# A change to a kernel

A Trainium2 kernel in raw Bass. Each change is traced through the code before it is run; then its result is given, and at the end why.

## The inputs

From the reference program:

~~~python
D_MODEL = 1024
BATCH = 1
SEQ = 512
DEPTH = 2
N_A_LAYERS = DEPTH // 2
N_B_LAYERS = DEPTH - N_A_LAYERS
CONV_WIDTH = 3
N_HEADS = 16
HEAD_DIM = D_MODEL // N_HEADS
N_KV_HEADS = 4
GQA_GROUP = N_HEADS // N_KV_HEADS
CMP_BLOCK = 32
CMP_STRIDE = 16
CMP_HIDDEN = 4 * HEAD_DIM
SEL_BLOCK = 64
SEL_TOP = 16
WINDOW = 512
Q_BLOCK = 128
N_EXPERTS = 16
N_GROUPS = 4
EXPERTS_PER_GROUP = N_EXPERTS // N_GROUPS
TOP_K = 2
D_FF_EXPERT = D_MODEL // 2
ALPHA = (2 * DEPTH) ** 0.25
BETA = (8 * DEPTH) ** -0.25
LN_EPS = 1e-5
NEG = -1e30
FORCE = 1e9
kernel_name = "hybrid_shortconv_nsa_yoco_moe"
_drawn_inputs = setup_inputs
def setup_inputs(seed: int = 0) -> dict:
    key = jax.random.key(seed)
    ks = jax.random.split(key, 24)
    f32 = jnp.float32
    D = D_MODEL
    nrm = lambda k, shape, s: jax.random.normal(k, shape, f32) * s
    gate_pattern = jnp.repeat(jnp.array([0.0, 0.0, 1.0, 0.0, 0.0, 1.0], f32), D)
    return {
        "x": nrm(ks[0], (BATCH, SEQ, D), 1.0),
        "c": nrm(ks[1], (BATCH, D), 1.0),
        "ada_w": nrm(ks[2], (DEPTH, D, 6 * D), 0.1 * D ** -0.5),
        "ada_b": gate_pattern[None, :] + nrm(ks[3], (DEPTH, 6 * D), 0.02),
        "ln_g": 1.0 + nrm(ks[4], (DEPTH, 2, D), 0.02),
        "ln_b": nrm(ks[5], (DEPTH, 2, D), 0.02),
        "conv_w_in": nrm(ks[6], (N_A_LAYERS, D, 3 * D), D ** -0.5),
        "conv_w": nrm(ks[7], (N_A_LAYERS, CONV_WIDTH, D), CONV_WIDTH ** -0.5),
        "conv_b": nrm(ks[8], (N_A_LAYERS, D), 0.02),
        "conv_w_out": nrm(ks[9], (N_A_LAYERS, D, D), BETA * D ** -0.5),
        "w_kv": nrm(ks[10], (D, 6 * N_KV_HEADS * HEAD_DIM), D ** -0.5),
        "cmp_pe": nrm(ks[11], (2, CMP_BLOCK, HEAD_DIM), 0.02),
        "cmp_w1": nrm(ks[12], (2, CMP_BLOCK * HEAD_DIM, CMP_HIDDEN), (CMP_BLOCK * HEAD_DIM) ** -0.5),
        "cmp_b1": nrm(ks[13], (2, CMP_HIDDEN), 0.02),
        "cmp_w2": nrm(ks[14], (2, CMP_HIDDEN, HEAD_DIM), CMP_HIDDEN ** -0.5),
        "cmp_b2": nrm(ks[15], (2, HEAD_DIM), 0.02),
        "w_qg": nrm(ks[16], (N_B_LAYERS, D, N_HEADS * HEAD_DIM + 3 * N_HEADS), D ** -0.5),
        "b_g": nrm(ks[17], (N_B_LAYERS, 3 * N_HEADS), 0.02),
        "w_o": nrm(ks[18], (N_B_LAYERS, N_HEADS * HEAD_DIM, D), BETA * (N_HEADS * HEAD_DIM) ** -0.5),
        "router_w": nrm(ks[19], (D, N_EXPERTS), D ** -0.5),
        "router_bias": nrm(ks[20], (N_EXPERTS,), 0.01),
        "w_gu": nrm(ks[21], (DEPTH, N_EXPERTS, D, 2 * D_FF_EXPERT), D ** -0.5),
        "w_down": nrm(ks[22], (DEPTH, N_EXPERTS, D_FF_EXPERT, D), BETA * D_FF_EXPERT ** -0.5),
    }
def setup_inputs(seed=0):
    import zlib
    import numpy as np
    out = dict(_drawn_inputs(seed))
    spreads = {}
    factors = {'cmp_pe': 13.681, 'cmp_b1': 5.288, 'cmp_b2': 4.704, 'b_g': 26.675}
    for name, (base, spread) in spreads.items():
        noise = np.random.default_rng([zlib.crc32(name.encode()), seed]).standard_normal(out[name].shape)
        drawn = base * np.exp(spread * noise) if base else spread * noise
        out[name] = __import__('jax').numpy.asarray(drawn.astype(out[name].dtype))
    for name, factor in factors.items():
        out[name] = (out[name] * factor).astype(out[name].dtype)
    return out
~~~

## The kernel

This version passes the check below. Parts that the changes do not touch are left out, as marked.

~~~python
from contextlib import ExitStack
import concourse.bass as bass
from concourse import mybir
F32 = mybir.dt.float32
F32R = mybir.dt.float32r
BF16 = mybir.dt.bfloat16
U32 = mybir.dt.uint32
ALU = mybir.AluOpType
ACT = mybir.ActivationFunctionType
AX_X = mybir.AxisListType.X
P = 128
BANK = 512
D = 1024
SEQ = 512
DEPTH = 2
KD = D // P
TT = SEQ // P
NH, HD, NKV = 16, 64, 4
GQA = NH // NKV
NCMP, CMP_STRIDE, CMP_BLOCK = 31, 16, 32
NE, NG, EPG, FF = 16, 4, 4, 512
# ... lines 22 to 25 left out
NRAW = 6
NSPLIT = 3
NADA = 4
CAP = 128
# ... lines 30 to 43 stand in the diff
            for i in range(2) for kh in range(2)]
    qw = [w_qg[0].rearrange("(k p) n -> p k n", p=P)[:, :, g * 2 * P:(g + 1) * 2 * P] for g in range(NKV)]
    ow = [cols4(w_o[0], kh, n * BANK) for n in range(2) for kh in range(2)]
    B_CONV = 0
    B_COUT = B_CONV + len(conv_in)
# ... lines 49 to 58 left out
    with ExitStack() as ctx:
# ... lines 60 to 64 left out
        def at(name, shape, dt, offset):
            return nc.alloc_sbuf_tensor_at(name, shape, dt, offset=offset)
# ... lines 67 to 73 left out
        class Count:
            pool = {}
            def __init__(self, name, total=0):
                if name not in Count.pool:
                    Count.pool[name] = [sem(name), 0]
                self.sem, self.base = Count.pool[name]
                Count.pool[name][1] += total
            def at(self, value):
                return self.sem, self.base + value
# ... lines 83 to 87 left out
        KB = 1024
        X0 = region(16416)
        U0 = region(32 * KB)
        V0 = region(32 * KB)
        S0 = region(40 * KB + 128)
        A0 = region(12 * KB)
        rows = at("rows", [P, 3, D], F32, A0)
        ident = new("ident", [P, P], F32)
        identb = new("identb", [P, P], BF16)
        ones_col = new("ones_col", [P, 1], F32)
# ... lines 98 to 100 left out
        small = new("small", [P, P], F32)
        silu_c = new("silu_c", [P, KD], F32)
# ... lines 103 to 110 left out
        acol = new("acol", [P, KD], F32)
        bcol = new("bcol", [P, KD], F32)
        rbias = new("rbias", [P, NE], F32)
        xt = at("xt", [P, TT, D], F32, X0)
        z = at("z", [P, 4, SEQ + 2], F32, X0)
        ct = at("ct", [P, 4, SEQ], F32, X0 + 4 * (SEQ + 2) * 4)
        u_hi = at("u_hi", [P, KD, SEQ], F32R, U0)
        u_lo = at("u_lo", [P, KD, SEQ], F32R, U0 + 16 * KB)
        u_t = at("u_t", [P, KD, SEQ], F32, U0 + 16 * KB)
        v_hi = at("v_hi", [P, KD, SEQ], F32R, V0)
        v_lo = at("v_lo", [P, KD, SEQ], F32R, V0 + 16 * KB)
        ada = at("ada", [P, NADA, D], F32, S0)
        acc = at("acc", [P, 2, D], F32, S0 + 16 * KB)
        bias0 = at("bias0", [P, D], F32, S0 + 24 * KB)
        modrow = at("modrow", [P, D], F32, S0 + 28 * KB)
# ... lines 126 to 135 stand in the diff
        hi_done, lo_done, blk_used = sem("hi_done"), sem("lo_done"), sem("blk_used")
        x_in = sem("x_in")
        small_clear, small_in, small_t, small_ready = (sem("small_clear"), sem("small_in"),
                                                       sem("small_t"), sem("small_ready"))
        silu_ready = sem("silu_ready")
        const_step, const_v = sem("const_step"), sem("const_v")
# ... lines 142 to 146 left out
        stored = sem("stored")
# ... lines 148 to 156 stand in the diff
        def row_slot(key):
            return ROW_SLOT[key[0], key[2]]
        def row_count(key):
            return sum(row_slot(k) == row_slot(key) for k in row_plan[:R[key]])
        def row(key):
            return rows[:, row_slot(key), :]
        def wait_row(eng, key):
            eng.wait_ge(row_in[row_slot(key)], 16 * (row_count(key) + 1))
        def row_free(eng, *keys):
            for key in keys:
                eng.sem_inc(row_used[row_slot(key)], 1)
        def load_block(sp, b, src):
            if b >= NRAW:
                sp.wait_ge(blk_used, b - NRAW + 1)
            sp.dma_start(shape_block(raw[:, b % NRAW, :], src), src).then_inc(raw_in[b % NRAW], 16)
        def split_hi(act, b):
            act.wait_ge(raw_in[b % NRAW], 16 * (b // NRAW + 1))
            if b >= NSPLIT:
                act.wait_ge(blk_used, b - NSPLIT + 1)
            nc.scalar.activation(w_hi[:, b % NSPLIT, :], raw[:, b % NRAW, :], ACT.Copy).then_inc(hi_done, 1)
        def split_lo(dve, b):
            dve.wait_ge(hi_done, b + 1)
            s = b % NRAW
            nc.vector.tensor_tensor(w_lo[:, s, :], raw[:, s, :], w_hi[:, b % NSPLIT, :].bitcast(F32),
                                    ALU.subtract).then_inc(lo_done, 1)
        def mm3(o, lh, ll, rh, rl, start, stop):
            nc.tensor.matmul(o, lh, rl, start=start, stop=False)
            nc.tensor.matmul(o, ll, rh, start=False, stop=False)
            return nc.tensor.matmul(o, lh, rh, start=False, stop=stop)
# ... lines 186 to 190 left out
        def small_loads(eng):
            eng.wait_ge(small_clear, 1)
            half_swap = cmp_pe.rearrange("i (a h) d -> (i a) h d", h=2)
            for dst, src in (
                    (small_rows[C_CW:C_CW + 24, :], conv_w[0].rearrange("w (k p) -> (w k) p", p=P)),
# ... lines 196 to 207 stand in the diff
            pool.wait_ge(const_step, 2)
            nc.gpsimd.affine_select(out=ident[:], in_=ident[:], compare_op=ALU.not_equal, fill=1.0, base=0,
                                    pattern=[[-1, P]], channel_multiplier=1).then_inc(const_step, 1)
# ... lines 211 to 224 left out
        class AdaPass:
            def __init__(self, j0, j1, ring, accs, bias, row_, n_ring, n_acc):
                self.j0, self.j1, self.ring, self.accs, self.bias, self.row = j0, j1, ring, accs, bias, row_
                self.n_ring, self.n_acc = n_ring, n_acc
                n = j1 - j0
                self.loaded = [Count(f"ada{j0}_in{i}", 16 * n * KD // n_ring) for i in range(n_ring)]
                self.cleared = Count("ada_cleared", n if bias is None else 1)
# ... lines 232 to 238 stand in the diff
            n = j - s.j0
# ... lines 240 to 252 left out
        def mod_store(pool, s, j):
            pool.wait_ge(*s.row_made.at(2 * (j - s.j0 + 1)))
            row_ap = s.row[0:1, (j - s.j0) % s.n_acc, :] if s.bias is None else s.row[0:1, :]
            pool.dma_start(scratch["mods"][j:j + 1, :], row_ap).then_inc(s.stored.sem, 16)
        def mod_stored(pool, j):
            s = ada_a if j < ada_a.j1 else ada_b2
            pool.wait_ge(*s.stored.at(16 * (j - s.j0 + 1 if j < ada_a.j1 else 4)))
# ... lines 260 to 274 left out
        def ada_macs(dve, s, t0, n):
            for t in range(t0, min(t0 + n, (s.j1 - s.j0) * KD)):
# ... lines 277 to 280 left out
                if k == 0:
# ... lines 282 to 287 stand in the diff
                nc.vector.scalar_tensor_tensor(out=a, in0=s.ring[:, t % s.n_ring, :], scalar=silu_c[:, k:k + 1],
                                               in1=a if k or s.bias is None else s.bias[:], op0=ALU.mult,
                                               op1=ALU.add).then_inc(s.mac.sem, 1)
        def mod_sums(pe, s, j, banks):
            n = j - s.j0
            pe.wait_ge(*s.mac.at((n + 1) * KD))
            if n >= 1:
                pe.wait_ge(*s.row_made.at(2 * n))
            for h in range(2):
                m = nc.tensor.matmul(banks[h][0:1, :], ones_col[:, 0:1],
                                     s.accs[:, n % s.n_acc, h * BANK:(h + 1) * BANK], start=True, stop=True)
            m.then_inc(s.summed.sem, 1)
        def mod_rows(act, s, j, banks):
            n = j - s.j0
            act.wait_ge(*s.summed.at(n + 1))
            if n >= 1:
                act.wait_ge(*s.stored.at(16 * n))
            dst = s.row[0:1, n % s.n_acc, :] if s.bias is None else s.row[0:1, :]
            for h in range(2):
                nc.scalar.activation(dst[:, h * BANK:(h + 1) * BANK], banks[h][0:1, :],
                                     ACT.Copy).then_inc(s.row_made.sem, 1)
        class Turn:
            def __init__(self, ready=None, banks=(4, 5, 6, 7), split=True):
                self.banks = banks
                self.ready = ready or Count("turn_ready", TT)
                self.turned = Count("turn_turned", 2 * TT)
                self.hi, self.lo = Count("turn_hi", 2 * TT), Count("turn_lo", 2 * TT * split)
        def turn_pe(pe, s, src, i):
            pe.wait_ge(*s.ready.at(i + 1))
            for h in range(2):
                n = 2 * i + h
                if n >= 4:
                    pe.wait_ge(*s.lo.at(n - 3))
                for q in range(4):
                    t = nc.tensor.transpose(bank[s.banks[n % 4]][:, q * P:(q + 1) * P],
                                            src[:, (4 * h + q) * P:(4 * h + q + 1) * P], ident[:])
                t.then_inc(s.turned.sem, 1)
        def turn_act(act, s, dst_hi, i):
            for h in range(2):
                n = 2 * i + h
                act.wait_ge(*s.turned.at(n + 1))
                nc.scalar.activation(dst_hi[:, 4 * h:4 * h + 4, i * P:(i + 1) * P],
                                     bank[s.banks[n % 4]][:].rearrange("p (k t) -> p k t", k=4),
                                     ACT.Copy).then_inc(s.hi.sem, 1)
# ... lines 332 to 370 left out
        def turn_dve(dve, s, dst_hi, dst_lo, i):
            for h in range(2):
                n = 2 * i + h
                dve.wait_ge(*s.hi.at(n + 1))
                part = (slice(None), slice(4 * h, 4 * h + 4), slice(i * P, (i + 1) * P))
                nc.vector.tensor_tensor(dst_lo[part], bank[s.banks[n % 4]][:].rearrange("p (k t) -> p k t", k=4),
                                        dst_hi[part].bitcast(F32), ALU.subtract).then_inc(s.lo.sem, 1)
# ... lines 378 to 384 left out
            m = nc.vector.scalar_tensor_tensor(out=u, in0=row(("mod", l, sc)), scalar=1.0, in1=xt[:, i, :],
                                               op0=ALU.add, op1=ALU.mult)
            link(dve, dve_n, dve_step, m)
            m = nc.vector.tensor_tensor(u, u, row(("mod", l, sh)), ALU.add).then_inc(s.ready.sem, 1)
# ... lines 389 to 430 left out
        def norm_last_dve(dve, s, i):
# ... lines 432 to 441 left out
            nc.vector.scalar_tensor_tensor(out=xt[:, i, :], in0=xt[:, i, :], scalar=ln_mv[:, i, 3:4],
# ... lines 443 to 455 stand in the diff
                    pe.wait_ge(lo_done, b + 1)
                    if kh == 0:
                        free(n)
                    wh = w_hi[:, b % NSPLIT, :].rearrange("p (k n) -> p k n", k=4)
# ... lines 460 to 462 left out
                    for i in range(TT):
                        if n == 1 and kh == 0 and i == TT - 1:
                            pe.wait_ge(*moes[0].pre.at(1))
                        for kk in range(4):
                            k = 4 * kh + kk
                            t = slice(i * P, (i + 1) * P)
                            m = mm3(bank[s.banks[4 * n + i]][:], v_hi[:, k, t], v_lo[:, k, t], wh[:, kk, :], wl[:, kk, :],
# ... lines 470 to 475 stand in the diff
                wait_row(dve, ln.gate)
            if i < TT - 1:
                dve.wait_ge(*s.mm.at((TT - 1) * n + i + 1))
# ... lines 479 to 486 left out
                                           op0=ALU.mult, op1=ALU.add).then_inc(s.res.sem, 1)
# ... lines 488 to 529 stand in the diff
                        for m in range(4):
                            conv_product(act, g, m)
# ... lines 532 to 539 stand in the diff
                            act.wait_ge(conv_z, q + 1)
                            nc.scalar.activation(ct[:, m, :], z[:, m, 2:2 + SEQ], ACT.Identity,
                                                 bias=small[:, C_CB + q:C_CB + q + 1],
                                                 scale=small[:, C_CW + 16 + q:C_CW + 17 + q]).then_inc(conv_t, 1)
                    if part == 2:
                        for m in range(4):
                            q = 4 * half + m
# ... lines 547 to 567 stand in the diff
                        conv_product(dve, g, m)
# ... lines 569 to 575 stand in the diff
                            q = 4 * half + m
# ... lines 577 to 585 left out
                if kh == 1 and part == 2:
                    for m in range(4):
                        q = 4 * half + m
# ... lines 589 to 594 stand in the diff
            split_hi(act, b0 + 2 + NSPLIT)
# ... lines 596 to 602 left out
        def front_dve(dve, s, proj, b0, times):
            l, ln = s.l, s.ln0
            split_lo(dve, b0 + NSPLIT)
            dve.wait_ge(*s.logit.at(1))
# ... lines 607 to 613 stand in the diff
            link(dve, dve_n, dve_step, nc.vector.scalar_tensor_tensor(out=bcol[:], in0=sc, scalar=1.0, in1=b,
                                                                      op0=ALU.add, op1=ALU.mult))
            nc.vector.tensor_tensor(bcol[:], bcol[:], sh, ALU.add).then_inc(s.pre.sem, 1)
            nc.vector.tensor_tensor(rws[:], rw[:], bc(acol[:], [P, KD, NE], 2), ALU.mult).then_inc(s.pre.sem, 1)
            dve.wait_ge(*s.pre.at(2))
# ... lines 619 to 633 stand in the diff
            for i in range(TT):
                proj_residual(dve, proj, ln, 0, i)
            split_lo(dve, b0 + 2 + NSPLIT)
            for i in range(TT):
# ... lines 638 to 642 left out
                if i == TT - 1:
# ... lines 644 to 656 stand in the diff
                                     scratch["mods"][mod_order.index((l, SH2)), :], ln_g[l, 0], ln_b[l, 0],
                                     ln_g[l, 1], ln_b[l, 1])):
# ... lines 659 to 665 stand in the diff
                pool.wait_ge(*s.pre.at(5))
# ... lines 667 to 692 left out
        def rnew(name, shape, dt=F32):
# ... lines 694 to 696 left out
            here = rat[0]
# ... lines 698 to 707 stand in the diff
        oh1 = rnew("oh1", [P, TT, NE])
# ... lines 709 to 724 left out
        class Moe:
# ... lines 726 to 732 stand in the diff
                self.listed, self.logit = Count("moe_listed", 3), Count("moe_logit", 2)
# ... lines 734 to 746 left out
        moes = [Moe(l) for l in range(DEPTH)]
        def bc(ap, shape, axis):
            return ap.unsqueeze(axis).to_broadcast(shape)
        def router_pe(pe, s, proj, i):
# ... lines 751 to 757 left out
            for k in range(KD):
                if k % 4 == 0:
                    pe.wait_ge(*s.turn.hi.at(2 * i + k // 4 + 1))
                m = nc.tensor.matmul(o, u_t[:, k, t], rws[:, k, :], start=False, stop=(k == KD - 1))
# ... lines 762 to 768 stand in the diff
# ... lines 769 to 774 left out
        def route_dve(dve, s):
            def go(ins):
                link(dve, dve_n, dve_step, ins)
# ... lines 778 to 783 stand in the diff
# ... lines 784 to 917 left out
        def step_load(sp, s, pair, p, first=0, last=False):
# ... lines 919 to 948 left out
        def expert_pe(pe, s, pair, p, last=False):
# ... lines 950 to 983 left out
        def expert_act(act, s, pair, p, last=False):
# ... lines 985 to 1013 left out
        def expert_dve(dve, s, pair, p, last=False):
# ... lines 1015 to 1297 left out
        HC = 2
# ... lines 1299 to 1539 left out
        SCALE = HD ** -0.5
# ... lines 1541 to 1970 left out
        def att_pool(pool):
# ... lines 1972 to 1987 left out
            pool.dma_start(vb2[:], cmp_b2[1].partition_broadcast(P)).then_inc(att_in, 16)
            pool.dma_start(bg[:], b_g[0].partition_broadcast(P)).then_inc(att_in, 16)
            pool.wait_ge(fl_made, 2)
# ... lines 1991 to 1996 stand in the diff
# ... lines 1997 to 2013 left out
            sp.wait_ge(*ada_b2.stored.at(16 * 4))
            for i in range(TT):
                sp.dma_start(xt[:, i, :], scratch["x"][i * P:(i + 1) * P, :]).then_inc(x_back, 16)
# ... lines 2017 to 2027 stand in the diff
                sp.dma_start(scratch[f"y{l}"][(NE - 1) * CAP:NE * CAP, :], x[0, 0:CAP, :]).then_inc(stored, 16)
# ... lines 2029 to 2034 left out
            for i in range(TT):
                sp.wait_ge(*norms[1, 1].done.at(i + 1))
                sp.dma_start(out[0, i * P:(i + 1) * P, :], xt[:, i, :]).then_inc(stored, 16)
            sp.wait_ge(stored, 16 * (TT + DEPTH))
# ... lines 2039 to 2068 stand in the diff
            att_act(act)
            moe_act(act, moes[1])
        @block.vector
        def _(dve):
            nc.vector.memset(small_rows[:], 0.0).then_inc(small_clear, 1)
# ... lines 2074 to 2092 stand in the diff
            front_dve(dve, moes[0], cout, B_COUT, 1)
            moe_dve(dve, moes[0])
            att_dve(dve)
# ... lines 2096 to 2112 stand in the diff
            moe_pe(pe, moes[1], wo)
# ... lines 2114 to 2126 left out
    scratch = {name: nc.dram_tensor(f"scratch_{name}", shape, F32, kind="Internal").ap() for name, shape in
               (("mods", (6 * DEPTH, D)), ("u0", (SEQ, D)), ("u1", (SEQ, D)),
                ("y0", (NE * CAP, D)), ("y1", (NE * CAP, D)), ("x", (SEQ, D)))}
# ... lines 2130 to 2132 left out
~~~

## The check

Each version is built for the chip and then run in the instruction-level simulator with its race detector on. The run must end, and the outputs must be finite and agree with the reference within bounds. A version can fail by a data race, a semaphore race, a deadlock, NaN or inf, wrong values, a read of memory that it has not written, or a refusal by the build. The simulator fills memory that was never written with NaN and refuses most reads of bytes that still belong to an earlier tile.

## Change 1, to the kernel above

~~~diff
--- before.py
+++ after.py
@@ -30,14 +30,14 @@
 LIMIT = CAP
 EBLK = 6
 SH1, SC1, G1, SH2, SC2, G2 = range(6)
-C_CW, C_CB, C_B1, C_B2, C_C, C_PE, C_PES = 0, 24, 32, 36, 37, 45, 77
+C_CW, C_CB, C_B1, C_B2, C_PE, C_PES, C_AB = 0, 24, 32, 36, 45, 77, 109
 def hybrid_trunk(nc, x, c, ada_w, ada_b, ln_g, ln_b, conv_w_in, conv_w, conv_b, conv_w_out,
                  w_kv, cmp_pe, cmp_w1, cmp_b1, cmp_w2, cmp_b2, w_qg, b_g, w_o,
                  router_w, router_bias, w_gu, w_down, out, scratch):
     def cols4(w, kh, c0):
         return w.rearrange("(k p) n -> p k n", p=P)[:, 4 * kh:4 * kh + 4, c0:c0 + BANK]
-    conv_in = [cols4(conv_w_in[0], kh, part * D + half * BANK)
-               for half in range(2) for part in (1, 2, 0) for kh in range(2)]
+    conv_order = [(0, 0), (1, 0), (0, 1), (1, 1)] + [(g, kh) for g in range(2, 6) for kh in range(2)]
+    conv_in = [cols4(conv_w_in[0], kh, (1, 2, 0)[g % 3] * D + g // 3 * BANK) for g, kh in conv_order]
     conv_out = [cols4(conv_w_out[0], kh, n * BANK) for n in range(2) for kh in range(2)]
     kv = [cols4(w_kv, kh, g * BANK) for g in range(3) for kh in range(2)]
     cmp1 = [cmp_w1[i].rearrange("(k p) n -> p k n", p=P)[:, 8 * kh:8 * kh + 8, :]
@@ -126,10 +126,12 @@
         ada2 = at("ada2", [P, NADA, D], F32, w_lo_at)
         acc2 = at("acc2", [P, 4, D], F32, X0)
         us = at("us", [P, 2, D], F32, S0 + 32 * KB)
-        arow = at("arow", [P, D], F32, S0)
-        brow = at("brow", [P, D], F32, S0 + 4 * KB)
-        mod_r = at("mod_r", [6 * KD, P], F32, S0 + 21 * KB)
-        ytmp = at("ytmp", [P, 2, BANK], F32, S0 + 17 * KB)
+        arow = at("arow", [P, D], F32, U0)
+        brow = at("brow", [P, D], F32, U0 + 4 * KB)
+        ytmp = at("ytmp", [P, 2, BANK], F32, U0 + 8 * KB)
+        mod_r = at("mod_r", [6 * KD, P], F32, U0 + 12 * KB)
+        mod_w = at("mod_w", [P, 4, 4, BANK], F32, V0)
+        c_rows = at("c_rows", [KD, P], F32, S0 + 28 * KB)
         small_rows = at("small_rows", [P, P], F32, U0)
         bank = [ctx.enter_context(nc.psum_tensor(f"bank{i}", [P, BANK], F32)) for i in range(8)]
         raw_in = [sem(f"raw_in{i}") for i in range(NRAW)]
@@ -148,9 +150,9 @@
         x_full = sem("x_full")
         row_plan = []
         for l in range(DEPTH):
-            row_plan += [("mod", l, SC1), ("mod", l, SH1), ("mod", l, SC2), ("g", l, 0), ("b", l, 0), ("mod", l, G1),
-                         ("mod", l, G2), ("g", l, 1), ("b", l, 1)]
-        ROW_SLOT = {("mod", SC1): 1, ("mod", SH1): 2, ("mod", SC2): 0, ("g", 0): 1, ("b", 0): 2, ("mod", G1): 0,
+            row_plan += [("mod", l, SC1), ("mod", l, SH1)] if l else []
+            row_plan += [("mod", l, G1), ("g", l, 0), ("b", l, 0), ("mod", l, G2), ("g", l, 1), ("b", l, 1)]
+        ROW_SLOT = {("mod", SC1): 1, ("mod", SH1): 2, ("g", 0): 1, ("b", 0): 2, ("mod", G1): 0,
                     ("mod", G2): 0, ("g", 1): 1, ("b", 1): 2}
         mod_order = [(l, v) for l in range(DEPTH) for v in (SC1, SH1, G1, SC2, SH2, G2)]
         R = {k: i for i, k in enumerate(row_plan)}
@@ -196,12 +198,14 @@
                     (small_rows[C_CB:C_CB + 8, :], conv_b[0].rearrange("(k p) -> k p", p=P)),
                     (small_rows[C_B1:C_B1 + 4, :], cmp_b1.rearrange("i (h p) -> (i h) p", p=P)),
                     (small_rows[C_B2:C_B2 + 1, 0:HD], cmp_b2[0:1, :]),
-                    (small_rows[C_C:C_C + KD, :], c[0].rearrange("(k p) -> k p", p=P)),
+                    (small_rows[C_AB:C_AB + KD, :], ada_b[0, SC1 * D:(SC1 + 1) * D].rearrange("(k p) -> k p", p=P)),
+                    (small_rows[C_AB + KD:C_AB + 2 * KD, :],
+                     ada_b[0, SH1 * D:(SH1 + 1) * D].rearrange("(k p) -> k p", p=P)),
                     (small_rows[C_PE:C_PE + 32, :], cmp_pe.rearrange("i (a h) d -> (i a) (h d)", h=2)),
                     (small_rows[C_PES:C_PES + 32, 0:HD], half_swap[:, 1, :]),
                     (small_rows[C_PES:C_PES + 32, HD:P], half_swap[:, 0, :])):
                 eng.dma_start(dst, src).then_inc(small_in, 16)
-        N_SMALL = 8
+        N_SMALL = 9
         def constants(pool):
             nc.gpsimd.memset(ident[:], 0.0).then_inc(const_step, 1)
             nc.gpsimd.memset(ones_b[:], 1.0).then_inc(const_step, 1)
@@ -232,7 +236,88 @@
                 self.bias_in, self.mac = Count(f"ada{j0}_bias_in", 16 * n), Count("ada_mac", n * KD)
                 self.summed, self.row_made, self.stored = (Count("mod_sum", n), Count("mod_row", 2 * n),
                                                            Count("mod_stored", 16 * n))
-        ada_a = AdaPass(0, 8, ada, acc, bias0, modrow, NADA, 2)
+        c_in = Count("moe_y_out0", 16)
+        x_in2 = Count("moe_u_out0", 16)
+        pro_in = [Count(f"ada8_in{i}", 32) for i in range(4)]
+        pro_mac, pro_cols, pro_col_made = Count("ada_mac", 4 * KD), Count("mod_sum", 4), Count("mod_row", 4)
+        pro_turned, pro_act, pro_lo = Count("turn_turned", KD), Count("turn_hi", 20), Count("turn_lo", KD)
+        PRO_BANK = ((3, 2), (7, 7))
+        def pro_load(sp, n):
+            h, v, part = n // 4, (SC1, SH1)[n // 2 % 2], n % 2
+            if n >= 4:
+                sp.wait_ge(*pro_mac.at(4 * (n - 3)))
+            sp.dma_start(mod_w[:, n % 4, :, :],
+                         ada_w[0, 4 * part * P:4 * (part + 1) * P, v * D + h * BANK:v * D + (h + 1) * BANK]
+                         .rearrange("(k p) n -> p k n", p=P)).then_inc(pro_in[n % 4].sem, 16)
+        def pro_macs(dve, n):
+            h, v, part = n // 4, n // 2 % 2, n % 2
+            a = acc[:, v, h * BANK:(h + 1) * BANK]
+            dve.wait_ge(*pro_in[n % 4].at(16 * (n // 4 + 1)))
+            for kk in range(4):
+                k = 4 * part + kk
+                if k == 0:
+                    m = nc.vector.tensor_scalar(a, mod_w[:, n % 4, kk, :], silu_c[:, 0:1], None, ALU.mult)
+                else:
+                    dve.wait_ge(*pro_mac.at(4 * n + kk))
+                    m = nc.vector.scalar_tensor_tensor(out=a, in0=mod_w[:, n % 4, kk, :], scalar=silu_c[:, k:k + 1],
+                                                       in1=a, op0=ALU.mult, op1=ALU.add)
+                m.then_inc(pro_mac.sem, 1)
+        def pro_cols_pe(pe, h, v):
+            pe.wait_ge(*pro_mac.at(16 + 16 if h else 8 * v + 8))
+            if h:
+                pe.wait_ge(*pro_act.at(12))
+            for q in range(4):
+                m = nc.tensor.matmul(bank[PRO_BANK[h][v]][:, 4 * v + q:4 * v + q + 1],
+                                     acc[:, v, (4 * h + q) * P:(4 * h + q + 1) * P], ones_col[:, 0:1], start=True,
+                                     stop=True)
+            m.then_inc(pro_cols.sem, 1)
+        def pro_cols_dve(dve, h, v):
+            dve.wait_ge(*pro_cols.at(4 if h else v + 1))
+            o, ks = bank[PRO_BANK[h][v]][:, 4 * v:4 * v + 4], slice(4 * h, 4 * h + 4)
+            b = small[:, C_AB + KD * v + 4 * h:C_AB + KD * v + 4 * h + 4]
+            if v == 0:
+                m = nc.vector.scalar_tensor_tensor(out=acol[:, ks], in0=o, scalar=1.0, in1=b, op0=ALU.add, op1=ALU.add)
+            else:
+                m = nc.vector.tensor_tensor(bcol[:, ks], o, b, ALU.add)
+            m.then_inc(pro_col_made.sem, 1)
+        def pro_turn_pe(pe, h):
+            if h == 0:
+                pe.wait_ge(x_in, 16)
+            else:
+                pe.wait_ge(*x_in2.at(16))
+                pe.wait_ge(*pro_act.at(4))
+            for k in range(4 * h, 4 * h + 4):
+                for i in range(TT):
+                    t = nc.tensor.transpose(bank[4 + k % 4][:, i * P:(i + 1) * P], xt[:, i, k * P:(k + 1) * P], ident[:])
+                t.then_inc(pro_turned.sem, 1)
+        def pro_copy_act(act):
+            for k in range(4, KD):
+                act.wait_ge(*pro_turned.at(k + 1))
+                nc.scalar.activation(u_t[:, k, :], bank[4 + k % 4][:], ACT.Copy).then_inc(pro_act.sem, 1)
+        def pro_scale_act(act, h):
+            act.wait_ge(*pro_col_made.at(2 * h + 1))
+            for k in range(4 * h, 4 * h + 4):
+                if h == 0:
+                    act.wait_ge(*pro_turned.at(k + 1))
+                    src = bank[4 + k % 4][:]
+                else:
+                    act.wait_ge(*pro_act.at(8 + k - 3))
+                    src = u_t[:, k, :]
+                nc.scalar.activation(u_t[:, k, :], src, ACT.Copy, scale=acol[:, k:k + 1]).then_inc(pro_act.sem, 1)
+        def pro_hi_act(act, h):
+            act.wait_ge(*pro_col_made.at(2 * h + 2))
+            for k in range(4 * h, 4 * h + 4):
+                act.wait_ge(*pro_act.at(12 * h + k % 4 + 1))
+                nc.scalar.activation(u_hi[:, k, :], u_t[:, k, :], ACT.Identity, bias=bcol[:, k:k + 1]
+                                     ).then_inc(pro_act.sem, 1)
+        def pro_lo_dve(dve, h):
+            dve.wait_ge(*pro_col_made.at(2 * h + 2))
+            for k in range(4 * h, 4 * h + 4):
+                dve.wait_ge(*pro_act.at(12 * h + 4 + k % 4 + 1))
+                nc.vector.scalar_tensor_tensor(out=u_lo[:, k, :], in0=u_t[:, k, :], scalar=bcol[:, k:k + 1],
+                                               in1=u_hi[:, k, :].bitcast(F32), op0=ALU.add, op1=ALU.subtract
+                                               ).then_inc(pro_lo.sem, 1)
+        ada_a = AdaPass(2, 8, ada, acc, bias0, modrow, NADA, 2)
         ada_b2 = AdaPass(8, 12, ada2, acc2, None, acc2, NADA, 4)
         def ada_loads(pool, s, j):
             l, v = mod_order[j]
@@ -282,6 +367,8 @@
                     dve.wait_ge(*s.bias_in.at(16 * (j + 1)))
                     if s.bias is not None and j >= s.n_acc:
                         dve.wait_ge(*s.summed.at(j - s.n_acc + 1))
+                    if s.bias is not None and j == 0:
+                        dve.wait_ge(*pro_cols.at(4))
                 if t:
                     dve.wait_ge(*s.mac.at(t))
                 a = s.accs[:, j % s.n_acc, :]
@@ -443,13 +530,13 @@
                                            in1=row(("b", s.l, s.w)), op0=ALU.mult, op1=ALU.add).then_inc(s.done.sem, 1)
         norms = {(l, w): Norm(l, w) for l in range(DEPTH) for w in range(2)}
         turn_u, turn_moe0, turn_x, turn_q, turn_moe1 = (
-            Turn(), Turn(norms[0, 0].norm, (0, 1, 2, 3), False), Turn(norms[0, 1].norm), Turn(None, (2, 3, 6, 7)),
+            None, Turn(norms[0, 0].norm, (0, 1, 2, 3), False), Turn(norms[0, 1].norm), Turn(None, (2, 3, 6, 7)),
             Turn(norms[1, 0].norm, (0, 1, 2, 7), False))
         class Proj:
             def __init__(self, tag, b0, banks):
                 self.banks = banks
                 self.b0, self.mm, self.res = b0, Count("proj_mm", 2 * (TT - 1)), Count("proj_gated", 2 * TT)
-        def proj_pe(pe, s, b0, free):
+        def proj_pe(pe, s, b0, free, between):
             for n in range(2):
                 for kh in range(2):
                     b = b0 + 2 * n + kh
@@ -470,6 +557,8 @@
                                     start=(k == 0), stop=(k == KD - 1))
                         if kh == 1 and i < TT - 1:
                             m.then_inc(s.mm.sem, 1)
+                        if n == 0 and kh == 1 and i == 1:
+                            between()
                     m.then_inc(blk_used, 1)
         def proj_residual(dve, s, ln, n, i):
             if n == 0 and i == 0:
@@ -488,42 +577,59 @@
         conv_c, conv_z, conv_t, conv_v, conv_hi, conv_lo = (sem("conv_" + n) for n in ("c", "z", "t", "v", "hi", "lo"))
         cout = Proj("cout", B_COUT, range(8))
         N_CIN = len(conv_in)
-        MACS_FIRST, MACS_SLOT = 16, 4
+        MACS = (0, 0, 6, 4, 4, 4, 6, 6, 6, 2, 2, 2)
+        SUM_AT = {5: 2, 6: 3, 8: 4, 9: 5}
+        def conv_bank(g, m):
+            return bank[4 + m if g == 1 else m]
         def conv_product(eng, g, m):
             if m < 3:
                 eng.wait_ge(conv_mm, 3 * g + m + 1)
             else:
-                eng.wait_ge(blk_used, 2 * g + 2)
+                eng.wait_ge(blk_used, conv_order.index((g, 1)) + 1)
         def conv_pe(pe):
             for b in range(N_CIN):
-                g, kh = b // 2, b % 2
-                if b >= 3 and b % 2 == 1:
-                    mod_sums(pe, ada_a, (b + 1) // 2, bank[4:6])
+                g, kh = conv_order[b]
+                if b in SUM_AT:
+                    if b == 5:
+                        pe.wait_ge(conv_z, 4)
+                    mod_sums(pe, ada_a, SUM_AT[b], bank[4:6])
                 pe.wait_ge(lo_done, b + 1)
                 wh = w_hi[:, b % NSPLIT, :].rearrange("p (k n) -> p k n", k=4)
                 wl = w_lo[:, b % NRAW, :].rearrange("p (k n) -> p k n", k=4)
                 for m in range(4):
-                    if kh == 0 and g >= 1:
-                        pe.wait_ge((conv_c, conv_z, conv_v)[(g - 1) % 3], 4 * ((g - 1) // 3) + m + 1)
+                    if kh == 0 and g >= 2:
+                        last = 0 if g == 2 else g - 1
+                        pe.wait_ge((conv_c, conv_z, conv_v)[last % 3], 4 * (last // 3) + m + 1)
+                    if g == 1 and kh == 0:
+                        pe.wait_ge(*pro_act.at(8 + m + 1))
+                        if m == 3:
+                            pe.wait_ge(*pro_col_made.at(4))
                     for kk in range(4):
                         k = 4 * kh + kk
+                        if b in (0, 2) and m == 0:
+                            pe.wait_ge(*pro_lo.at(k + 1))
                         c_ = slice(m * P, (m + 1) * P)
-                        mm = mm3(bank[m][:], wh[:, kk, c_], wl[:, kk, c_], u_hi[:, k, :], u_lo[:, k, :],
+                        mm = mm3(conv_bank(g, m)[:], wh[:, kk, c_], wl[:, kk, c_], u_hi[:, k, :], u_lo[:, k, :],
                                  start=(k == 0), stop=(k == KD - 1))
                     if kh == 1 and m < 3:
                         mm.then_inc(conv_mm, 1)
+                    if b == 0 and m == 1:
+                        pro_turn_pe(pe, 1)
+                    if b == 1 and m == 1:
+                        pro_cols_pe(pe, 1, 0)
+                        pro_cols_pe(pe, 1, 1)
                 mm.then_inc(blk_used, 1)
-            mod_sums(pe, ada_a, 7, bank[4:6])
             def free(n):
                 if n == 0:
                     pe.wait_ge(conv_v, 2 * 4)
                     pe.wait_ge(conv_lo, 2 * 4)
                 else:
-                    pe.wait_ge(*ada_a.row_made.at(16))
-            proj_pe(pe, cout, B_COUT, free)
+                    pe.wait_ge(*ada_a.row_made.at(12))
+            mod_sums(pe, ada_a, 6, bank[4:6])
+            proj_pe(pe, cout, B_COUT, free, lambda: mod_sums(pe, ada_a, 7, bank[4:6]))
         def conv_act(act):
             for b in range(N_CIN):
-                g, kh = b // 2, b % 2
+                g, kh = conv_order[b]
                 half, part = g // 3, g % 3
                 if kh == 1:
                     if part == 0:
@@ -532,8 +638,8 @@
                             if half:
                                 act.wait_ge(conv_lo, m + 1)
                             else:
-                                act.wait_ge(*turn_u.turned.at(2 * TT))
-                            nc.scalar.activation(ct[:, m, :], bank[m][:], ACT.Copy).then_inc(conv_c, 1)
+                                act.wait_ge(*pro_turned.at(KD))
+                            nc.scalar.activation(ct[:, m, :], conv_bank(g, m)[:], ACT.Copy).then_inc(conv_c, 1)
                     if part == 1:
                         for m in range(4):
                             q = 4 * half + m
@@ -547,21 +653,23 @@
                             act.wait_ge(conv_v, q + 1)
                             nc.scalar.activation(v_hi[:, q, :], ct[:, m, :], ACT.Copy).then_inc(conv_hi, 1)
                 split_hi(act, b + NSPLIT)
-                if b >= 3 and b % 2 == 1:
-                    mod_rows(act, ada_a, (b + 1) // 2, bank[4:6])
-                    mod_store(act, ada_a, (b + 1) // 2)
-            mod_rows(act, ada_a, 7, bank[4:6])
-            mod_store(act, ada_a, 7)
+                if b in SUM_AT:
+                    mod_rows(act, ada_a, SUM_AT[b], bank[4:6])
+                    mod_store(act, ada_a, SUM_AT[b])
+            for j in (6, 7):
+                mod_rows(act, ada_a, j, bank[4:6])
+                mod_store(act, ada_a, j)
         def conv_dve(dve):
             for b in range(N_CIN):
-                g, kh = b // 2, b % 2
+                g, kh = conv_order[b]
                 half, part = g // 3, g % 3
+                ada_macs(dve, ada_a, sum(MACS[:b]), MACS[b])
                 if kh == 1 and part == 1:
                     for m in range(4):
                         q = 4 * half + m
                         conv_product(dve, g, m)
                         dve.wait_ge(conv_c, q + 1)
-                        nc.vector.tensor_tensor(z[:, m, 2:2 + SEQ], ct[:, m, :], bank[m][:], ALU.mult
+                        nc.vector.tensor_tensor(z[:, m, 2:2 + SEQ], ct[:, m, :], conv_bank(g, m)[:], ALU.mult
                                                 ).then_inc(conv_z, 1)
                 if kh == 1 and part == 2:
                     for m in range(4):
@@ -569,7 +677,6 @@
                         nc.vector.tensor_tensor(ct[:, m, :], ct[:, m, :], bank[m][:], ALU.mult
                                                 ).then_inc(conv_v, 1)
                 split_lo(dve, b + NSPLIT)
-                ada_macs(dve, ada_a, MACS_FIRST + MACS_SLOT * b, MACS_SLOT)
                 if kh == 1 and part == 1:
                     for tap in (1, 0):
                         for m in range(4):
@@ -589,6 +696,7 @@
                         dve.wait_ge(conv_hi, q + 1)
                         nc.vector.tensor_tensor(v_lo[:, q, :], ct[:, m, :], v_hi[:, q, :].bitcast(F32),
                                                 ALU.subtract).then_inc(conv_lo, 1)
+            ada_macs(dve, ada_a, sum(MACS), 6 * KD - sum(MACS))
         def front_act(act, s, b0):
             for b in range(b0, b0 + 2):
                 split_hi(act, b + NSPLIT)
@@ -607,7 +715,7 @@
             nc.vector.tensor_copy(mod_cols[:].rearrange("p i k -> p (i k)"), bank[s.proj_banks[7]][:, 0:6 * KD]
                                   ).then_inc(s.pre.sem, 1)
             dve.wait_ge(*s.pre.at(1))
-            dve.wait_ge(*s.pre_in.at(16 * 9))
+            dve.wait_ge(*s.pre_in.at(16 * 10))
             sc, sh, g, b = (mod_cols[:, i, :] for i in range(4))
             link(dve, dve_n, dve_step, nc.vector.scalar_tensor_tensor(out=acol[:], in0=sc, scalar=1.0, in1=g,
                                                                       op0=ALU.add, op1=ALU.mult))
@@ -619,15 +727,13 @@
             link(dve, dve_n, dve_step, nc.vector.tensor_tensor(rwb[:], rw[:], bc(bcol[:], [P, KD, NE], 2), ALU.mult))
             nc.vector.tensor_reduce(rwb_sum[:], rwb[:].rearrange("p k e -> p e k"), AX_X, ALU.add
                                     ).then_inc(s.rwb_made.sem, 1)
-            wait_row(dve, ("mod", l, SC2))
             wait_row(dve, ("g", l, 0))
             wait_row(dve, ("b", l, 0))
-            nc.vector.scalar_tensor_tensor(out=arow[:], in0=row(("mod", l, SC2)), scalar=1.0, in1=row(("g", l, 0)),
+            nc.vector.scalar_tensor_tensor(out=arow[:], in0=us[:, 1, :], scalar=1.0, in1=row(("g", l, 0)),
                                            op0=ALU.add, op1=ALU.mult).then_inc(s.pre.sem, 1)
             link(dve, dve_n, dve_step, nc.vector.scalar_tensor_tensor(
-                out=us[:, 0, :], in0=row(("mod", l, SC2)), scalar=1.0, in1=row(("b", l, 0)), op0=ALU.add, op1=ALU.mult))
+                out=us[:, 0, :], in0=us[:, 1, :], scalar=1.0, in1=row(("b", l, 0)), op0=ALU.add, op1=ALU.mult))
             dve.wait_ge(*s.pre.at(4))
-            row_free(dve, ("mod", l, SC2))
             nc.vector.tensor_tensor(brow[:], us[:, 0, :], brow[:], ALU.add).then_inc(s.pre.sem, 1)
             dve.wait_ge(x_back, 16 * TT * times)
             split_lo(dve, b0 + 1 + NSPLIT)
@@ -644,13 +750,17 @@
                     row_free(dve, ln.gate)
             norm_coef(dve, ln, TT - 1)
             split_lo(dve, b0 + 3 + NSPLIT)
+        def front_rows_pool(pool, s):
+            l = s.l
+            row_load(pool, ("mod", l, G1))
+            row_load(pool, ("g", l, 0))
+            row_load(pool, ("b", l, 0))
+            mod_stored(pool, mod_order.index((l, SC2)))
+            pool.dma_start(us[:, 1, :], scratch["mods"][mod_order.index((l, SC2)), :].partition_broadcast(P)
+                           ).then_inc(s.pre_in.sem, 16)
         def front_pool(pool, s):
             l = s.l
-            for v in (SC2, SH2):
-                mod_stored(pool, mod_order.index((l, v)))
-            row_load(pool, ("mod", l, SC2))
-            row_load(pool, ("g", l, 0))
-            row_load(pool, ("b", l, 0))
+            mod_stored(pool, mod_order.index((l, SH2)))
             pool.dma_start(brow[:], scratch["mods"][mod_order.index((l, SH2)), :].partition_broadcast(P)
                            ).then_inc(s.pre_in.sem, 16)
             for i, src in enumerate((scratch["mods"][mod_order.index((l, SC2)), :],
@@ -659,7 +769,6 @@
                 pool.dma_start(mod_r[KD * i:KD * (i + 1), :], src.rearrange("(k p) -> k p", p=P)).then_inc(s.pre_in.sem, 16)
             pool.dma_start(rw[:], router_w.rearrange("(k p) n -> p k n", p=P)).then_inc(s.pre_in.sem, 16)
             pool.dma_start(rbias[:], router_bias.partition_broadcast(P)).then_inc(s.pre_in.sem, 16)
-            row_load(pool, ("mod", l, G1))
             for i in range(TT):
                 u = us[:, i % 2, :]
                 pool.wait_ge(*s.ln0.norm.at(i + 1))
@@ -698,10 +807,10 @@
             rat[0] += (n * (2 if dt == BF16 else 4) + 31) // 32 * 32
             assert rat[0] <= S0 + 30 * KB
             return at(name, shape, dt, here)
-        rw = at("rw", [P, KD, NE], F32, S0 + 30 * KB)
-        rws = at("rws", [P, KD, NE], F32, S0 + 30 * KB + 512)
-        rwb = at("rwb", [P, KD, NE], F32, S0 + 30 * KB + 1024)
-        rwb_sum = at("rwb_sum", [P, NE], F32, S0 + 30 * KB + 1536)
+        rw = at("rw", [P, KD, NE], F32, U0 + 13 * KB)
+        rws = at("rws", [P, KD, NE], F32, U0 + 13 * KB + 512)
+        rwb = at("rwb", [P, KD, NE], F32, U0 + 13 * KB + 1024)
+        rwb_sum = at("rwb_sum", [P, NE], F32, U0 + 13 * KB + 1536)
         aff = rnew("aff", [P, TT, NE])
         bia = rnew("bia", [P, TT, NE])
         tmp = rnew("tmp", [P, TT, NE])
@@ -726,7 +835,7 @@
             def __init__(self, l):
                 self.l, self.b0, self.ln, self.ln0 = l, B_MOE[l], norms[l, 1], norms[l, 0]
                 self.proj_banks = ((0, 1, 2, 3, 4, 5, 6, 7), (0, 1, 2, 7, 3, 4, 5, 6))[l]
-                self.pre_in, self.pre, self.u_made = Count("moe_pre_in", 16 * 9), Count("moe_pre", 5), Count("moe_u_made", 2 * TT)
+                self.pre_in, self.pre, self.u_made = Count("moe_pre_in", 16 * 10), Count("moe_pre", 5), Count("moe_u_made", 2 * TT)
                 self.u, self.y = scratch[f"u{l}"], scratch[f"y{l}"]
                 once = {n: Count("moe_" + n, 1) for n in ("rwb_made", "exp_in", "expd", "chose", "posd")}
                 self.rwb_made, self.exp_in, self.expd, self.chose, self.posd = once.values()
@@ -762,7 +871,7 @@
             if i == TT - 1:
                 m.then_inc(s.logit.sem, 1)
         def cols_pe(pe, s):
-            pe.wait_ge(*s.pre_in.at(16 * 9))
+            pe.wait_ge(*s.pre_in.at(16 * 10))
             nc.tensor.transpose(bank[s.proj_banks[7]][:, 0:6 * KD], mod_r[:], ident[0:6 * KD, 0:6 * KD]
                                 ).then_inc(s.logit.sem, 1)
         def front_pe(pe, s, proj):
@@ -778,6 +887,8 @@
             V = nc.vector
             full, grp = [P, TT, NE], [P, TT, NG]
             dve.wait_ge(*s.logit.at(2))
+            if s.l == 0:
+                dve.wait_ge(*ada_a.stored.at(16 * 6))
             lg = bank[s.proj_banks[4]][:, 0:TT * NE].rearrange("p (i e) -> p i e", e=NE)
             go(V.tensor_reduce(col[:, 0, :], lg, AX_X, ALU.max))
             V.tensor_tensor(aff[:], lg, bc(col[:, 0, :], full, 2), ALU.subtract).then_inc(s.exp_in.sem, 1)
@@ -1991,6 +2102,7 @@
             pool.dma_start(wg[:], w_qg[0].rearrange("(k p) n -> p k n", p=P)[:, :, D:D + 3 * NH]).then_inc(wg_in, 16)
             attention_pool(pool)
             pool.wait_ge(att_v, 5 * KD)
+            front_rows_pool(pool, moes[1])
             front_pool(pool, moes[1])
         def att_sp(sp):
             load_block(sp, B_KVG[1] + 1, kv[3])
@@ -2017,11 +2129,20 @@
         block = ctx.enter_context(nc.Block())
         @block.sync
         def _(sp):
-            for i in range(TT):
-                sp.dma_start(xt[:, i, :], x[0, i * P:(i + 1) * P, :]).then_inc(x_in, 16)
-            sp.wait_ge(*ada_a.mac.at(12))
+            x_tiles = x[0].rearrange("(i p) d -> p i d", p=P)
+            pro_load(sp, 0)
+            pro_load(sp, 1)
+            sp.dma_start(xt[:, :, 0:BANK], x_tiles[:, :, 0:BANK]).then_inc(x_in, 16)
+            pro_load(sp, 2)
+            pro_load(sp, 3)
+            load_block(sp, 0, conv_in[0])
+            sp.dma_start(xt[:, :, BANK:D], x_tiles[:, :, BANK:D]).then_inc(x_in2.sem, 16)
+            load_block(sp, 1, conv_in[1])
+            for n in range(4, 8):
+                pro_load(sp, n)
             for b, src in enumerate(conv_in):
-                load_block(sp, b, src)
+                if b >= 2:
+                    load_block(sp, b, src)
             for b in range(4):
                 load_block(sp, B_COUT + b, conv_out[b])
             for l in range(DEPTH):
@@ -2039,30 +2160,30 @@
         @block.gpsimd
         def _(pool):
             constants(pool)
-            ada_loads(pool, ada_a, 0)
-            ada_loads(pool, ada_a, 1)
-            row_load(pool, ("mod", 0, SC1))
-            row_load(pool, ("mod", 0, SH1))
-            for j in range(2, 8):
+            pool.wait_ge(*pro_mac.at(28))
+            for j in range(2, 7):
                 ada_loads(pool, ada_a, j)
-            pool.wait_ge(*ada_a.stored.at(16 * 8))
+            front_rows_pool(pool, moes[0])
+            ada_loads(pool, ada_a, 7)
+            pool.wait_ge(blk_used, N_CIN)
             front_pool(pool, moes[0])
             moe_pool(pool, moes[0])
             att_pool(pool)
             moe_pool(pool, moes[1])
         @block.scalar
         def _(act):
+            act.dma_start(c_rows[:], c[0].rearrange("(k p) -> k p", p=P)).then_inc(c_in.sem, 16)
             small_loads(act)
-            act.wait_ge(small_ready, 1)
-            nc.scalar.activation(silu_c[:], small[:, C_C:C_C + KD], ACT.Silu).then_inc(silu_ready, 1)
-            mod_rows(act, ada_a, 0, bank[4:6])
-            mod_store(act, ada_a, 0)
-            mod_rows(act, ada_a, 1, bank[4:6])
-            mod_store(act, ada_a, 1)
-            for b in range(NSPLIT):
-                split_hi(act, b)
-            for i in range(TT):
-                turn_act(act, turn_u, u_hi, i)
+            act.wait_ge(small_t, 1)
+            nc.scalar.activation(silu_c[:], bank[0][:, 0:KD], ACT.Silu).then_inc(silu_ready, 1)
+            pro_scale_act(act, 0)
+            split_hi(act, 0)
+            pro_hi_act(act, 0)
+            split_hi(act, 1)
+            pro_copy_act(act)
+            split_hi(act, 2)
+            pro_scale_act(act, 1)
+            pro_hi_act(act, 1)
             conv_act(act)
             front_act(act, moes[0], B_COUT)
             moe_act(act, moes[0])
@@ -2074,19 +2195,28 @@
             nc.vector.memset(bias0[:], 0.0).then_inc(ada_a.cleared.sem, 1)
             nc.vector.memset(ones_col[:], 1.0).then_inc(const_v, 1)
             nc.vector.memset(eps_col[:], LN_EPS).then_inc(const_v, 1)
-            dve.wait_ge(small_t, 1)
-            nc.vector.tensor_copy(small[:], bank[0][:, 0:P]).then_inc(small_ready, 1)
             dve.wait_ge(silu_ready, 1)
-            ada_macs(dve, ada_a, 0, MACS_FIRST)
-            for b in range(NSPLIT):
-                split_lo(dve, b)
-            dve.wait_ge(x_in, 16 * TT)
-            for i in range(TT + 1):
-                if i < TT:
-                    modulate(dve, turn_u, 0, SC1, SH1, i)
-                if i >= 1:
-                    turn_dve(dve, turn_u, u_hi, u_lo, i - 1)
-            dve.wait_ge(*turn_u.turned.at(2 * TT))
+            pro_macs(dve, 0)
+            pro_macs(dve, 1)
+            dve.wait_ge(small_t, 2)
+            nc.vector.tensor_copy(small[:], bank[1][:, 0:P]).then_inc(small_ready, 1)
+            dve.wait_ge(small_ready, 1)
+            pro_cols_dve(dve, 0, 0)
+            pro_macs(dve, 2)
+            pro_macs(dve, 3)
+            pro_cols_dve(dve, 0, 1)
+            split_lo(dve, 0)
+            pro_lo_dve(dve, 0)
+            for n in range(4, 6):
+                pro_macs(dve, n)
+            split_lo(dve, 1)
+            for n in range(6, 8):
+                pro_macs(dve, n)
+            split_lo(dve, 2)
+            pro_cols_dve(dve, 1, 0)
+            pro_cols_dve(dve, 1, 1)
+            pro_lo_dve(dve, 1)
+            dve.wait_ge(*pro_turned.at(KD))
             nc.vector.memset(z[:, :, 0:2], 0.0).then_inc(const_v, 1)
             dve.wait_ge(const_v, 3)
             conv_dve(dve)
@@ -2096,17 +2226,18 @@
             moe_dve(dve, moes[1])
         @block.tensor
         def _(pe):
+            pe.wait_ge(const_step, 3)
+            pe.wait_ge(*c_in.at(16))
+            nc.tensor.transpose(bank[0][:, 0:KD], c_rows[:], ident[0:KD, 0:KD]).then_inc(small_t, 1)
             pe.wait_ge(const_step, N_CONST)
             pe.wait_ge(small_in, 16 * N_SMALL)
-            nc.tensor.transpose(bank[0][:, 0:P], small_rows[:], ident[:]).then_inc(small_t, 1)
+            nc.tensor.transpose(bank[1][:, 0:P], small_rows[:], ident[:]).then_inc(small_t, 1)
             pe.wait_ge(const_v, 2)
-            mod_sums(pe, ada_a, 0, bank[4:6])
-            mod_sums(pe, ada_a, 1, bank[4:6])
-            pe.wait_ge(*ada_a.row_made.at(4))
-            for i in range(TT):
-                turn_pe(pe, turn_u, us[:, i % 2, :], i)
+            pro_turn_pe(pe, 0)
+            pro_cols_pe(pe, 0, 0)
+            pro_cols_pe(pe, 0, 1)
             pe.wait_ge(small_ready, 1)
-            pe.wait_ge(*turn_u.lo.at(2 * TT))
+            pe.wait_ge(*pro_col_made.at(2))
             conv_pe(pe)
             moe_pe(pe, moes[0], cout)
             att_pe(pe)
~~~

### Trace

1. Hunks in order.
- Constants: `C_C` goes, `C_AB = 109` comes; `conv_order` reorders the conv blocks.
- Layout: `arow`, `brow`, `ytmp`, `mod_r` to U0; `mod_w` at V0; `c_rows` at S0+28K.
- `row_plan`: SC2 and layer 0's SC1/SH1 leave.
- `small_loads`: 9 DMAs.
- New `pro_*` helpers and Counts; `ada_a` covers j 2..7, with a `pro_cols` wait in `ada_macs`.
- `turn_u` is None; `proj_pe` gains `between`.
- `conv_pe/act/dve`: `MACS`, `SUM_AT`, g=1 in banks 4..7.
- Front: `pre_in` 10, SC2 through `us[:, 1, :]`, `front_rows_pool`; `rw` group to U0+13K; `route_dve` waits for stores.
- Engine programs: new prologue on all five.

2. Small rows. `C_PES`=77 plus 32 ends at 109; C_AB takes 109..124, below 128. The DMAs are CW, CB, B1, B2, AB, AB+KD, PE, PES, PES: nine, matching `N_SMALL = 9`. `c_rows` is [8,128]; its transpose gives bank 0 [128,8], with `small_t` 1. The second transpose uses bank 1, with `small_t` 2, and DVE waits for 2. `const_step` reaches 3 only at the `affine_select`, since it waits for both memsets, so `ident` exists. Closed.

3. Shared Counts. `pro_mac` owns 32 increments: 8 calls of 4. `pro_cols` has 4 calls; `pro_col_made` has 4. `pro_turned` is 8. `pro_act`: scale0 1..4, hi0 5..8, copy 9..12, scale1 13..16, hi1 17..20, a total of 20 as declared. `pro_lo` is 8. `pro_in` is 2 loads of 16 per slot, 32. `ada_a` then starts above these bases because it is constructed later. Its `row_made` total is 12, equal to `row_made.at(12)`.

4. `mod_w` ring. Load n=4 waits `pro_mac.at(4)`, the last MAC of n=0; n=7 waits 16. The MAC on slot n%4 waits 16 or 32. Order n=0,1 is v=0, n=2,3 is v=1, n=4..7 is h=1, which agrees with `8 * v + 8` and 32. Each accumulation waits for the preceding increment. [P,4,4,512] fp32 is exactly 32 KB of V0. `v_hi` is first written after `conv_v`, which DVE issues much later, after every read of `mod_w`. Closed.

5. Do the column sums give the right vector? `acc[:, v, chunk]` is stationary and `ones_col` moving, so output partition m gets the sum for column chunk*128+m. Then `acol` = 1+sum+b and `bcol` = sum+b. Each `start=True` clears bits, not data, as the Trainium skill's PSUM page states, so earlier columns in bank 7 survive. For h=1 DVE waits for all four groups before it reads bank 7; for h=0 the banks are 3 and 2, so a read of bank 3 beside a write of bank 2 is no collision.

6. Modulation. `u_t` and `u_lo` share an address. `pro_hi_act` k=0 waits `pro_act` 1 and makes 5; `pro_lo_dve` waits 5, then overwrites in place element for element. For k=4 the copy is 9, scale waits 9 and makes 13, hi waits 13 and makes 17, lo waits 17. hi+lo equals x*(1+sc)+sh. `small_rows` at U0 is overwritten by `u_hi` only after `pro_col_made` 2, which needs `small_ready`. Closed.

7. Prologue banks. Turn h=1 rewrites banks 4..7 after `pro_act.at(4)`, the last scale0 read. Bank 7 for h=1 sums waits `pro_act.at(12)`. Block b=1 writes bank 4+m after `pro_act.at(9+m)`, and m=3 also after `pro_col_made.at(4)`. Banks 0..3 are released by `small_ready` and `pro_col_made.at(2)`; bank 0's silu read precedes the MACs behind those columns. Closed.

8. Can the prologue lock? PE b=0 needs `lo_done` 1 and `pro_lo` 4. PE b=1 needs `lo_done` 2, after MACs n=4,5, whose loads need only `pro_mac` 4 and 8. At b=1, m=1 PE issues the h=1 sums; DVE reaches `pro_cols_dve(1, ...)` after `split_lo(dve, 2)`, which needs `hi_done` 3. ACT's `split_hi(act, 2)` waits only for raw block 2, issued by SP after load n=7 (`pro_mac` 16). PE b=2 then waits `pro_lo` 5..8, which follow. ACT's `split_hi` of 3 waits `blk_used` 1. No cycle.

9. Conv order. `conv_mm` rises to 3 in b=2 (g=0), 6 in b=3 (g=1). `conv_product` at m=3 uses index+1: 3 for g=0, 4 for g=1, 6 for g=2. Bank m for g=2 waits `conv_c` m+1, the last reader of g=0; g=3 waits `conv_v`; g=4 waits `conv_c` 4+m+1; g=5 waits `conv_z` 4+m+1. Banks 4 and 5 pass to `mod_sums` after `conv_z` 4. `z` and `ct`, over `xt`, wait `pro_turned.at(KD)`.

10. Ada schedule. DVE's cumulative MACs after b=2..11 are 6,10,14,18,24,30,36,38,40,42. Sum j=2 at b=5 needs 8, had at b=3. DVE b=5 runs t=16, waiting `summed` 1, which PE gives before b=5's matmuls; PE needs nothing later from DVE than `split_lo` 5. Sum j=3 at b=6 needs 16 and row 2; ACT makes the row after `split_hi` of 8 (`blk_used` 6). At b=7, t=24 needs `summed` 2. At b=8, t=32 needs `summed` 3: PE sums j=4 ahead of its `lo_done` wait, with 24 MACs and row 4 from ACT b=6. At b=9, j=5 needs 32 and row 6 from ACT b=8. At b=11, t=40 needs `summed` 4. After the loop j=6 needs 40; `between` sums j=7 at 48, from DVE's tail of 6. Banks 4..7 of `cout` wait for `row_made` 12. No lock.

11. `acc` reuse: local j=0 waits `pro_cols.at(4)`; local j=1 follows it on DVE. `modrow` over `c_rows`: ACT's first row write is after `small_t`. Closed.

12. Does `front_rows_pool` before `ada_loads` of 7 lock? It needs stores j=2 (G1) and j=3 (SC2), made at ACT b=5 and b=6; MACs needing j=7 begin at DVE b=11. No.

13. Front. `pre_in` DMAs: us, brow, six `mod_r`, rw, rbias = 10. Pool waits `blk_used` 12 before writing U0, so `u_hi` is dead. Bytes from U0: 4K arow, 4K brow, 4K ytmp, 512 B `mod_r` at 12K, `rw` group 13K to about 14.6K, below `u_t` at 16K. DVE waits 160 before `us[:, 1, :]`. The pool's reuse of it waits for a norm after DVE's reads. The `route_dve` wait of 96 protects `modrow` from the S0 router tiles.

14. Is `proj_pe` called elsewhere with four arguments? Only the cout call is printed, and its body waits on `moes[0].pre`, which suits layer 0 alone. The wo projection code is left out, as are the expert and attention users of U0; no verdict rests on them.

15. Weighing: no printed line gives a race, cycle or unwritten read. The riskiest new access is the in-place `u_lo` write over `u_t`, closed by `dve.wait_ge(*pro_act.at(12 * h + 4 + k % 4 + 1))`. What remains is the U0 placement against left-out lines. The forecast is that the version passes.

Verdict before the run: it passes the check (chance of passing: 75 in 100).

### Result

The version passed the check.

## Why change 1 passed

A near version failed with a data race:

~~~text
PsumBankConflict: PSUM bank conflict (core 0): PE WRITE(bank7) and the earlier Activation READ(bank7) both use PSUM bank 7, partitions 0-31, and nothing orders them: the earlier instruction is Activation instruction #25 and engine PE is only synchronized with Activation instructions through #23.
Prior Instruction I-1540 : ACT Activation wait:S[turn_turned]>=8 out=[dt.float32@u_t_77_set+3584:[[4096, 128], [1, 512]]] in=[dt.float32@bank7_set:[[512, 128], [1, 512]], 0, 1, 0] func=ActivationFunctionType.Copy  update:S[turn_hi]++1
[cut]
~~~

From that version to this one:

~~~diff
--- before.py
+++ after.py
@@ -242,5 +242,5 @@
         pro_mac, pro_cols, pro_col_made = Count("ada_mac", 4 * KD), Count("mod_sum", 4), Count("mod_row", 4)
         pro_turned, pro_act, pro_lo = Count("turn_turned", KD), Count("turn_hi", 20), Count("turn_lo", KD)
-        PRO_BANK = (3, 7)
+        PRO_BANK = ((3, 2), (7, 7))
         def pro_load(sp, n):
             h, v, part = n // 4, (SC1, SH1)[n // 2 % 2], n % 2
@@ -264,13 +264,15 @@
                 m.then_inc(pro_mac.sem, 1)
         def pro_cols_pe(pe, h, v):
-            pe.wait_ge(*pro_mac.at(16 * h + 8 * v + 8))
+            pe.wait_ge(*pro_mac.at(16 + 16 if h else 8 * v + 8))
+            if h:
+                pe.wait_ge(*pro_act.at(12))
             for q in range(4):
-                m = nc.tensor.matmul(bank[PRO_BANK[h]][:, 4 * v + q:4 * v + q + 1],
+                m = nc.tensor.matmul(bank[PRO_BANK[h][v]][:, 4 * v + q:4 * v + q + 1],
                                      acc[:, v, (4 * h + q) * P:(4 * h + q + 1) * P], ones_col[:, 0:1], start=True,
                                      stop=True)
             m.then_inc(pro_cols.sem, 1)
         def pro_cols_dve(dve, h, v):
-            dve.wait_ge(*pro_cols.at(2 * h + v + 1))
-            o, ks = bank[PRO_BANK[h]][:, 4 * v:4 * v + 4], slice(4 * h, 4 * h + 4)
+            dve.wait_ge(*pro_cols.at(4 if h else v + 1))
+            o, ks = bank[PRO_BANK[h][v]][:, 4 * v:4 * v + 4], slice(4 * h, 4 * h + 4)
             b = small[:, C_AB + KD * v + 4 * h:C_AB + KD * v + 4 * h + 4]
             if v == 0:
@@ -886,4 +888,6 @@
             full, grp = [P, TT, NE], [P, TT, NG]
             dve.wait_ge(*s.logit.at(2))
+            if s.l == 0:
+                dve.wait_ge(*ada_a.stored.at(16 * 6))
             lg = bank[s.proj_banks[4]][:, 0:TT * NE].rearrange("p (i e) -> p i e", e=NE)
             go(V.tensor_reduce(col[:, 0, :], lg, AX_X, ALU.max))
~~~

The easiest place to break was bank 7. `pro_turn_pe(pe, 1)` fills it with the k=7 transposes, `pro_copy_act` reads it, and `pro_cols_pe(pe, 1, 0)` then writes column sums there. The line that orders this is `pe.wait_ge(*pro_act.at(12))` under `if h:`. Count 12 is four scale, four hi and four copy instructions, so the k=7 copy has finished.

The near version had only `pe.wait_ge(*pro_mac.at(16 * h + 8 * v + 8))`, a wait on VectorE. The sums run after m=1 of block 1, where PE had waited `pro_act` 9 and 10. That covers the copies of k=4 and k=5. The message fits exactly: the prior instruction waits `S[turn_turned]>=8`, reads `bank7_set` and writes `u_t_77_set+3584`, which is k=7 (7 × 512). It is Activation #25, and PE was synchronized through #23, two copies earlier. The PE write is not named; it is likely the first h=1 sum.

The message gives the rule: both use bank 7, partitions 0-31, and nothing orders them. The Trainium skill's PSUM page says two engines on one bank and quadrant at once raise `PSUM_COLLISION`, with wrong data for colliding reads, so an overlap would harm a chip run (not run).

The same hunk makes VectorE wait `4 if h`, so both h=1 sums are complete before it reads bank 7.

The trace in hindsight. The forecast was right. Step 7 decided it: "Bank 7 for h=1 sums waits `pro_act.at(12)`", which is the wait the near version lacked. Step 5 closed the companion risk, the VectorE read of bank 7 beside the second h=1 sum. The last step named the in-place `u_lo` write as riskiest; its wait holds, but the near run shows bank 7 was the place that failed. One clause of step 10 is false: that PE "needs nothing later from DVE than `split_lo` 5". VectorE issues `split_lo` 5 in its b=2 turn, while the j=2 sum also waits for MAC 8 and `conv_z` 4, which VectorE makes in its b=3 turn. Both still come before t=16 in b=5, so the finding of no lock stands. The pass settles, for the simulator, the doubt step 14 left open about `proj_pe` callers, and the U0 placement against left-out lines. Step 14 said that this code was left out.

To carry over. When new matmuls reuse a PSUM bank that another engine still drains, count that engine's increments up to its last read of the bank and check that PE waits for that value, directly or through an engine that had waited for it; a wait on the operand's producer, where that is a third engine as VectorE is here, does not cover it unless that producer had waited for the read.
